# A change to a kernel

A Trainium2 kernel in raw Bass. Each change is traced through the code before it is run; then its result is given, and at the end why.

## The inputs

From the reference program:

~~~python
D_MODEL = 1024
BATCH = 1
SEQ = 512
DEPTH = 2
DEC_BATCH = 1
DEC_SEQ = 32
PAST_LEN = 1024
CHUNK = 64
Q_BLOCK = 128
MLA_HEADS = 8
MLA_D_NOPE = 64
MLA_D_ROPE = 32
MLA_D_V = 64
MLA_Q_RANK = 256
MLA_KV_RANK = 256
MLA_SCALE = (MLA_D_NOPE + MLA_D_ROPE) ** -0.5
ROPE_THETA = 10000.0
MASK_VALUE = -1e30
HG_HEADS = 4
HG_DK = 128
HG_DV = 128
LB_TINY = 1e-30
CM_CHUNK = 128
CM_GROUPS = 4
CM_WIDTH = 512
CM_GROUP_DIM = CM_WIDTH // CM_GROUPS
D_FF = -(-8 * D_MODEL // (3 * 256)) * 256
ALPHA = (2 * DEPTH) ** 0.25
BETA = (8 * DEPTH) ** -0.25
EPS = 1e-5
SPLIT_SIZES = (MLA_Q_RANK, MLA_KV_RANK, MLA_D_ROPE,
               HG_HEADS * HG_DK, HG_HEADS * HG_DK, HG_HEADS * HG_DV, HG_HEADS * HG_DV,
               CM_WIDTH, CM_WIDTH, D_MODEL, D_MODEL, D_MODEL)
D_IN = sum(SPLIT_SIZES)
kernel_name = "hybrid_mla_hgrn2_chunkmlp_stream_step"
~~~

The reference program's inputs, by name, type and shape:

~~~text
x_prompt: float32 [1, 512, 1024]
x_sample: float32 [1, 32, 1024]
cache_mla_ckv: float32 [2, 1, 1024, 256]
cache_mla_krope: float32 [2, 1, 1024, 32]
state_hgrn: float32 [2, 1, 4, 128, 128]
emb_ln_g: float32 [1024]
emb_ln_b: float32 [1024]
w_in: float32 [2, 1024, 6688]
q_norm_g: float32 [2, 256]
w_uq: float32 [2, 256, 768]
w_uk: float32 [2, 256, 8, 64]
kv_norm_g: float32 [2, 256]
w_uv: float32 [2, 256, 8, 64]
hg_lb: float32 [2, 512]
hg_norm_g: float32 [2, 4, 128]
cm_ln_g: float32 [2, 512]
cm_ln_b: float32 [2, 512]
cm_ws: float32 [2, 4, 128, 128]
cm_bs: float32 [2, 4, 128]
w_pa: float32 [2, 512, 1024]
w_pb: float32 [2, 512, 1024]
w_pc: float32 [2, 512, 1024]
w_o: float32 [2, 1024, 1024]
ln1_g: float32 [2, 1024]
ln1_b: float32 [2, 1024]
w_up: float32 [2, 1024, 5632]
w_down: float32 [2, 2816, 1024]
ln2_g: float32 [2, 1024]
ln2_b: float32 [2, 1024]
~~~

## The kernel

This version passes the check below. Parts that the changes do not touch are left out, as marked.

~~~python
from contextlib import ExitStack
import itertools
import numpy as np
import concourse.bass as bass
from concourse import mybir
F32 = mybir.dt.float32
F32R = mybir.dt.float32r
BF16 = mybir.dt.bfloat16
U8 = mybir.dt.uint8
ALU = mybir.AluOpType
ACT = mybir.ActivationFunctionType
AX = mybir.AxisListType
P = 128
DEPTH, D = 2, 1024
NP, NS = 512, 32
T = NP + NS
HALF = T // 2
PAST = 1024
KD = D // P
QR, KVR, ROPE, NOPE, HEADS, DV = 256, 256, 32, 64, 8, 64
QD = NOPE + ROPE
SCALE = QD ** -0.5
MASKED = -1e30
HH, CW, FF = 4, 512, 2816
KF = FF // P
ALPHA = (2 * DEPTH) ** 0.25
EPS = 1e-5
LB_TINY = 1e-30
POOL_LO = (1, 3, 5)
# ... lines 30 to 32 left out
RAW = 4
SLOT = 8 * P
U_CV, U_CU, U_HI, U_HF, U_HQ, U_HG, U_MC, U_CKV, U_CQ, U_KR = 0, 4, 8, 12, 16, 20, 24, 40, 42, 44
U_UV, U_MB, U_MA, U_WO, U_UP, U_DN, UNITS = 46, 48, 68, 84, 92, 136, 160
# ... lines 37 to 48 left out
ROWS_LATER, VALUES_LATER = 8, 3
# ... lines 50 to 63 left out
        return next(j for j, slot in enumerate(slots) if slot[:3] == ("part", U_MB + 1 + 5 * r, 0)) + i
# ... lines 65 to 86 left out
        slot = at_slot(r, 2)
        tensor(slot, "latent_q", r)
        other("ACT", ends[slot] + DUE["ql_out"], "ql_out", r)
        slot = at_slot(r, -5) if r else 2
# ... lines 91 to 130 left out
    for name, slot in MA_STEPS.items():
# ... lines 132 to 197 left out
        program(nc, A, OUT, ctx)
# ... lines 199 to 205 stand in the diff
    cst = sb("cst", [P, 2 * P + T + 1])
    levelmask = sb("levelmask", [P, len(LEVELS), P], U8)
    ones = sb("ones", [P, 3, P])
    vecs, vcol = sb("vecs", [64, P]), sb("vcol", [P, 64])
    pvec, pcol, lbcol, lbl = sb("pvec", [32, P]), sb("pcol", [P, 32]), sb("lbcol", [P, 4, DEPTH, HH]), sb("lbl", [P, 2, HH])
    tmp, gs = sb("tmp", [P, T]), sb("gs", [P, 2, T])
    small = sb("small", [P, 160])
    ident, upper = cst[:, 0:P], cst[:, P:2 * P]
# ... lines 214 to 219 stand in the diff
    base = nc.sbuf_base - REGION
    HR_CHUNKS = ((0, 1), (2, 3), (4,))
    H_STD, H_RSTD, L_STD, L_RSTD = 96, 116, 136, 146
    TOKENS = (0, P, 2 * P, 3 * P, T - P)
    def at_off(name, off, shape, dt=F32):
        size = 4 * int(np.prod(shape[1:]))
        assert off + size <= REGION, name
        return nc.alloc_sbuf_tensor_at(name, shape, dt, offset=base + off)
# ... lines 228 to 230 left out
    mh, ml = at_off("mh", 34816, [P, KD, T], F32R), at_off("ml", 52224, [P, KD, T], F32R)
# ... lines 232 to 238 stand in the diff
    yah, yal = at_off("yah", 17408, [P, 4, T], F32R), at_off("yal", 26112, [P, 4, T], F32R)
    Q, K, F = at_off("Q", 34816, [P, HH, T]), at_off("K", 43520, [P, HH, T]), at_off("F", 52224, [P, HH, T])
# ... lines 241 to 245 left out
    S = at_off("S", 101376, [P, 2, HH, P])
# ... lines 247 to 272 left out
    acc = [ctx.enter_context(nc.psum_tensor(f"acc{i}", [P, 1024], F32)) for i in range(2)]
# ... lines 274 to 281 left out
    for n in range(UNITS + 2):
        two = U_MB <= n < U_MA and unit_mb(n)[0] is not None
        count[n % RAW] += 32 if two else 16
        LOAD_AT.append(count[n % RAW])
    for s in range(RAW):
        PER[f"load{s}"] = count[s] - (16 if s < 2 else 0)
# ... lines 288 to 297 stand in the diff
        "f_sig": 4, "f_done": 8,
# ... lines 299 to 302 left out
        "q_tile": 8, "q_nope": 8, "q_rope": 8, "q_turned": 8, "uv_copy": 2, "uk_copy": 4, "ql_rope": 8,
# ... lines 304 to 310 stand in the diff
    used = {}
    def S_(name):
# ... lines 313 to 320 stand in the diff
        return S_(name), layer * PER[name] + (k + BEFORE.get(name, 0))
    def x_split(layer, k):
        which, k = k // KD, k % KD
        mine = [j for j in range(KD) if (j in POOL_LO) == (k in POOL_LO)]
        return at("x_lo_pool" if k in POOL_LO else "x_lo_dve", layer, len(mine) * which + mine.index(k) + 1)
    DMA_SEMS = {"mask_rows", "load0", "load1", "load2", "load3", "vec_load", "cm_load", "s_load", "s_out", "ktm_out",
                "c_load", "v_out", "xin_load", "y_out", "const_load", "xv_load"}
    tile_at, group_at = {}, {}
# ... lines 329 to 339 left out
    def tile_view(t):
        return acc[t % 2][:, :].rearrange("p (b c) -> p b c", b=2)[:, :, 0:HALF]
    def flat_view(t):
        return acc[t % 2][:, 0:T].rearrange("p (b c) -> p b c", b=2)
    def wide_group(name):
        b = group_at[name] % 4
        return ring[:, 512 * b:512 * b + T].rearrange("p (b c) -> p b c", b=2)
    def mean_view(which):
        if which:
# ... lines 349 to 358 stand in the diff
        return (pta, ptb)[e // 2 % 2][:, e % 2, 0:nk]
    def two(ap):
        return ap.rearrange("p (b c) -> p b c", b=2)
    def tile_freed(name, layer, i=0, per=0):
        t = tile_at[name]
        return at(f"tile_free{t % 2}", layer, t // 2 + 1 + (per // 2) * i)
    def tile_free(name, times=1):
        return inc(f"tile_free{tile_at[name] % 2}", times)
    def group_ready(name, layer):
        return at("group_ready", layer, group_at[name] + 1)
# ... lines 369 to 371 left out
    def group_free(name):
        return inc(f"group_free{group_at[name] % 4}")
    def gbank(name):
        return bank[group_at[name] % 4]
# ... lines 376 to 400 left out
    def _(sp):
        def load(l, n, dst, src, i=0, per=0, first=True):
# ... lines 403 to 406 left out
        for c in (0, 2):
            sp.dma_start(xin[:, c, :], x_tiles[c]).then_inc(S_(f"xin{c}_load"), 16)
        sp.dma_start(xin[96:128, 4, :], A["x_sample"].rearrange("b t d -> (b t) d")).then_inc(S_("xin4_load"), 16)
# ... lines 410 to 416 stand in the diff
# ... lines 417 to 474 left out
    def _(pe):
        ngroup = [0]
        ntile = [0]
        def group(name, layer, pro=False):
            g = ngroup[0]
            ngroup[0] += 1
            group_at[name] = g
            if not (pro and g < 4):
                if pro:
                    pe.wait_ge(S_(f"group_free{g % 4}"), g // 4)
                else:
                    pe.wait_ge(*at(f"group_free{g % 4}", layer, g // 4))
            return bank[g % 4]
        def tile(name, layer, i=0, per=0):
            t = ntile[0]
            ntile[0] += 1
            tile_at[name] = t
            pe.wait_ge(*at(f"tile_free{t % 2}", layer, t // 2 + (per // 2) * i))
# ... lines 493 to 500 stand in the diff
                    pe.wait_ge(*ready(a))
                c = off + a * kw + col
                for q, (w, x) in enumerate(((w1, hi), (w1, lo), (w2, hi))):
                    for b in range(2):
                        last = pe.matmul(dst[:, b * 512:b * 512 + HALF], w[:, c:c + P],
                                         x[:, k0 + a, b * HALF:(b + 1) * HALF],
                                         start=start and a == 0 and q == 0, stop=stop and a == ks - 1 and q == 2)
            return last
        def token_major(layer, first, name):
            dsts = None
            for n in range(4):
                unit_ready(layer, first + n)
                if dsts is None:
                    dsts = [group(f"{name}{c}", layer) for c in range(4)] + [tile(f"{name}4", layer)]
                w1, w2 = whi[n % 2], wlo[n % 2]
                for c in range(5):
                    t0 = c * P if c < 4 else T - P
# ... lines 518 to 545 left out
        ngroup[0] = 0
# ... lines 547 to 631 left out
        def spread(dst, col, r, w):
            return pe.transpose(dst[:, col:col + w], small[P - w:P, r:r + 1].broadcast_to([w, P]), ident[P - w:P, P - w:P])
# ... lines 634 to 657 left out
        def row_rstd(dst, first):
            for c, t0 in enumerate(TOKENS):
                last = spread(dst, c * P, first + c, P if c < 4 else NS)
            return last
# ... lines 662 to 788 left out
        def early_mean(layer, which, name):
            pe.wait_ge(*tile_freed(name, layer))
# ... lines 791 to 796 stand in the diff
            for c, t0 in enumerate(TOKENS):
                pe.matmul(squares[:, c:c + 1], sq[:, 0, t0:t0 + P], ones_d[:, 0:1], start=c == 0, stop=False, skip_group_check=True)
            pe.wait_ge(*at("res_s", layer, 8 * (which + 1)))
            for c, t0 in enumerate(TOKENS):
                last = pe.matmul(sums[:, c:c + 1], ysum[:, t0:t0 + P], ones_d[:, 0:1], start=c == 0, stop=True, skip_group_check=True)
            last.then_inc(*inc("group_ready"))
            pe.wait_ge(*at("ln_sq", layer, KD * (which + 1)))
# ... lines 804 to 830 stand in the diff
# ... lines 831 to 903 left out
            pe.sem_inc(*inc("group_ready"))
# ... lines 905 to 971 left out
            for k in range(KD):
# ... lines 973 to 976 left out
                else:
                    wide(dst, U_WO + k, 5, mh, ml, stop=False)
# ... lines 979 to 1004 stand in the diff
                    n = U_DN + 3 * c + j
                    unit_ready(l, n)
# ... lines 1007 to 1015 left out
            assert ntile[0] == TILES, (ntile, TILES)
        ngroup[0] = ntile[0] = 0
# ... lines 1018 to 1024 stand in the diff
                    last.then_inc(S_("y_group"), 1)
        for c in (4, 0, 1, 2, 3):
# ... lines 1027 to 1032 left out
            else:
                pe.wait_ge(S_("y_act" if c == 2 else "y_dve"), 1)
# ... lines 1035 to 1041 stand in the diff
    def _(act):
        def copy(dst, src):
            return act.activation(dst, src, ACT.Copy)
        def loaded(l, n, i=0, per=0):
            act.wait_ge(S_(f"load{n % RAW}"), l * PER[f"load{n % RAW}"] + (LOAD_AT[n] + 4 * per * i))
        def slot_free(l, n, i=0, per=0):
            act.wait_ge(*at("w_used", l, max(n - 1, 0) + per * i))
        def hi_part(l, n, i=0, per=0, times=1, width=SLOT):
# ... lines 1050 to 1059 stand in the diff
            r = raw3(n, 4, ROPE)
            w = whi[n % 2][:, 0:512].rearrange("p (k c) -> p k c", c=P)
# ... lines 1062 to 1077 left out
        def next_hi(l, n):
# ... lines 1079 to 1098 left out
        def gate(l, name, n, k):
            act.wait_ge(*used_unit(l, n))
            if k >= 2:
                act.wait_ge(*tile_freed(f"p{name}{k - 2}", l))
            act.activation(two(gs[:, k % 2, :]), tile_view(tile_at[f"g{name}{k}"]), ACT.Sigmoid).then_inc(*tile_free(f"g{name}{k}"))
# ... lines 1104 to 1137 stand in the diff
        def x_to_features(c):
            w, t0, s0 = (P, c * P, 0) if c < 4 else (NS, NP, 96)
# ... lines 1140 to 1162 left out
        for k in range(KD):
            act.wait_ge(S_("emb_ready"), k + 1)
# ... lines 1165 to 1171 stand in the diff
                if c < 4:
                    act.wait_ge(*group_ready(f"cv{c}", l))
                    act.activation(vcm[:, c, :], gbank(f"cv{c}")[:, :], ACT.Gelu).then_inc(*group_free(f"cv{c}"))
# ... lines 1175 to 1182 left out
            act.activation(small[:, 40:45], small[:, 10:20].rearrange("p (c s) -> p c s", s=2)[:, :, 1], ACT.Sqrt,
                           bias=eps).then_inc(*inc("cv_std"))
# ... lines 1185 to 1430 left out
            for k in range(KD):
                next_hi(l, U_WO + k + 1)
                if k == 0:
# ... lines 1434 to 1439 stand in the diff
                    scaled_lo(6)
# ... lines 1441 to 1478 stand in the diff
    @block.vector
    def _(dve):
        def tt(out, a, b, op):
            return dve.tensor_tensor(out, a, b, op)
        def f32(ap):
            return ap.bitcast(F32)
# ... lines 1485 to 1494 stand in the diff
            if n in (U_KR, U_KR + 1):
                dve.wait_ge(*at("w_hi", l, n + 1))
# ... lines 1497 to 1518 left out
            elif U_MA <= n < U_WO:
                lo_part(l, n, width=4 * P if unit_ma(n)[1] else SLOT)
            elif U_DN <= n < UNITS:
# ... lines 1522 to 1533 stand in the diff
                tt(two(ysum[:, :]), two(ysum[:, :]), tile_view(tile_at[name]), ALU.add).then_inc(*inc("res_s"))
            tt(two(y[:, k, :]), two(y[:, k, :]), tile_view(tile_at[name]), ALU.add).then_inc(*tile_free(name))
# ... lines 1536 to 1540 left out
        def add_to_sum(l, which, k, i):
            if i > 1:
                dve.wait_ge(*at("res_s", l, 8 * which + i - 1))
            tt(ysum[:, :], y[:, 0, :] if k == 1 else ysum[:, :], y[:, k, :], ALU.add).then_inc(*inc("res_s"))
        def early_center(l, which, k):
            if k == 0:
# ... lines 1547 to 1603 stand in the diff
        dve.memset(small[:, :], 0.0).then_inc(S_("set_a"), 1)
        for name in PRIMED["vector"]:
            dve.sem_inc(S_(name), 1)
# ... lines 1607 to 1660 left out
# ... lines 1661 to 1667 stand in the diff
            for n in range(1, 4):
                next_lo(l, n + 1)
# ... lines 1670 to 1687 left out
            def mixed(c):
                dve.wait_ge(*group_ready(f"mix{c}", l))
                w, t0 = (P, c * P) if c < 4 else (NS, NP)
# ... lines 1691 to 1706 left out
# ... lines 1707 to 1712 stand in the diff
                        dve.wait_ge(*group_ready(f"ws{g_}", l))
                        tt(wsT[:, g_, :], gbank(f"ws{g_}")[:, 0:P], upper, ALU.mult).then_inc(*group_free(f"ws{g_}"))
# ... lines 1715 to 1981 left out
            for step, *arg in merge_a_order("DVE"):
# ... lines 1983 to 1995 left out
                elif step == "merge":
# ... lines 1997 to 2001 left out
                    dve.wait_ge(*tile_freed(f"pa{k}", l))
                    dve.scalar_tensor_tensor(m[:, k, :], ga[:, k, :], 0.5, m[:, k, :], ALU.mult, ALU.add).then_inc(*inc("mrg_m"))
                elif step == "m_lo":
# ... lines 2005 to 2057 stand in the diff
    @block.gpsimd
    def _(pool):
# ... lines 2060 to 2063 left out
        def f32(ap):
            return ap.bitcast(F32)
        def layer_norm(l, which):
            for k in range(1, 7):
                pool.wait_ge(*at("ln_sq", l, KD * which + k + 1))
                passed(pool, "pool")
                if k > 1:
# ... lines 2071 to 2081 stand in the diff
                pool.dma_start(vecs[r:r + k, :], A[name].rearrange("l (k p) -> l k p", p=P)[l]).then_inc(S_("vec_load"), 16)
# ... lines 2083 to 2146 left out
~~~

## The check

Each version is built for the chip and then run in the instruction-level simulator with its race detector on. The run must end, and the outputs must be finite and agree with the reference within bounds. A version can fail by a data race, a semaphore race, a deadlock, NaN or inf, wrong values, a read of memory that it has not written, or a refusal by the build. The simulator fills memory that was never written with NaN and refuses most reads of bytes that still belong to an earlier tile.

## Change 1, to the kernel above

~~~diff
--- before.py
+++ after.py
@@ -199,7 +199,8 @@
 def program(nc, A, OUT, ctx):
     def sb(name, shape, dt=F32):
         return ctx.enter_context(nc.sbuf_tensor(name, shape, dt))
-    xh, xl = sb("xh", [P, KD, T], F32R), sb("xl", [P, KD, T], F32R)
+    xgh, xgl = sb("xh", [P, KD, T + 2], F32R), sb("xl", [P, KD, T + 2], F32R)
+    xh, xl = xgh[:, :, 2:T + 2], xgl[:, :, 2:T + 2]
     raw = [sb(f"raw{i}", [P, SLOT]) for i in range(RAW)]
     whi = [sb(f"whi{i}", [P, SLOT], F32R) for i in range(2)]
     wlo = [sb(f"wlo{i}", [P, SLOT], F32R) for i in range(2)]
@@ -214,6 +215,8 @@
     rot, late = cst[:, 2 * P:2 * P + T], cst[:, 2 * P + T:2 * P + T + 1]
     ones_d, ones_kv, ones_v = ones[:, 0, :], ones[:, 1, :], ones[:, 2, :]
     V_QG, V_KVG, V_HGG, V_L1G, V_L1B, V_L2G, V_L2B, NV = 0, 2, 4, 8, 16, 24, 32, 40
+    V_AG, V_AB = NV, NV + KD
+    UP_COL = 156
     assert DEPTH == 2
     REGION = 126592
     arena = sb("arena", [P, REGION // 4])
@@ -232,7 +235,7 @@
     sq = at_off("sq", 115328, [P, 4, T])
     hh, hl = at_off("hh", 17408, [P, KF, T], F32R), at_off("hl", 65280, [P, KF, T], F32R)
     ysum = at_off("ysum", 113152, [P, T])
-    wxh, wxl = at_off("wxh", 104448, [P, SLOT], F32R), at_off("wxl", 108544, [P, SLOT], F32R)
+    rs = at_off("rs", 124032, [P, T])
     ych, ycl = at_off("ych", 17408, [P, 4, T], F32R), at_off("ycl", 26112, [P, 4, T], F32R)
     cqh, cql = at_off("cqh", 17408, [P, 2, T], F32R), at_off("cql", 21760, [P, 2, T], F32R)
     ckvh, ckvl = at_off("ckvh", 26112, [P, 2, T], F32R), at_off("ckvl", 30464, [P, 2, T], F32R)
@@ -288,10 +291,12 @@
     PER.update({
         "tile_free0": 0, "tile_free1": 0, "group_ready": 212,
         "group_free0": 53, "group_free1": 53, "group_free2": 53, "group_free3": 53,
-        "x_hi": 16, "x_lo_pool": 2 * len(POOL_LO), "x_lo_dve": 2 * (KD - len(POOL_LO)), "ln_biased": len(POOL_LO) + KD,
-        "ln_ahead": 2, "ln_stat": 2, "ln_centered": 14, "ln_exact": 16, "ln_square": 2, "ln_var": 2, "ln_std": 2, "ln_sq": 16, "sq_sum": 12,
-        "ln_rstd": 2, "ln_scaled": 16,
-        "res_a": 16, "res_b": 16, "res_s": 16,
+        "x_hi": KD, "x_lo_pool": len(POOL_LO), "x_lo_dve": KD - len(POOL_LO), "ln_biased": KD,
+        "ln_ahead": 2, "ln_stat": 2, "ln_centered": 14, "ln_exact": 8, "ln_square": 2, "ln_var": 2, "ln_std": 2, "ln_sq": 16, "sq_sum": 12,
+        "ln_rstd": 2, "ln_scaled": 8,
+        "res_a": 8, "res_b": 8, "res_s": 16,
+        "xu_col_hi": 1, "xu_col_lo": 1, "xu_hi": KD, "xu_lo": KD, "ln_r": 1, "ln_m": 1,
+        "x_prod": KD, "x_norm": KD, "x_res": KD,
         "vec_load": 16 * 7, "cm_load": 16 * 4, "lb_done": 2,
         "cv_stats": 5, "cv_var": 5, "cv_std": 1, "cv_rstd": 1, "cv_norm": 5, "cv_gain": 5, "cv_done": 5,
         "cm_wsTs0": 1, "cm_wsTs": 1, "cm_mixed": 5, "yc_hi": 1, "yc_lo": 1,
@@ -304,7 +309,7 @@
         "a_max": 32, "a_bias": 32, "a_inv": 32, "a_prob": 32,
         "c_load": 32, "c_new": 3, "s_fill": 3, "s_fill2": 1, "s_max": 2, "s_bias": 2, "s_exp": 2, "s_inv": 2, "s_prob": 2,
         "ya_hi": 2, "ya_lo": 2, "mrg_t": 8, "mrg_m": 8, "m_hi": 8, "m_lo": 8,
-        "up_sig": KF, "h_hi": KF, "h_lo": KF,
+        "up_lin": 2 * KF, "up_sig": KF, "up_gate": KF, "up_h": KF, "h_hi": KF, "h_lo": KF,
         "v_out": 16, "mask_rows": 16 * 4,
     })
     sem = {}
@@ -313,8 +318,15 @@
         if name not in sem:
             sem[name] = ctx.enter_context(nc.semaphore(name))
         return sem[name]
+    first_layer = [True]
+    def layers():
+        for l in range(DEPTH):
+            first_layer[0] = l == 0
+            yield l
+        first_layer[0] = True
     def inc(name, times=1):
-        used[name] = used.get(name, 0) + times
+        if first_layer[0]:
+            used[name] = used.get(name, 0) + times
         return S_(name), (16 if name in DMA_SEMS else 1)
     def at(name, layer, k):
         assert k + BEFORE.get(name, 0) > 0 or isinstance(layer, int) and layer > 0, name
@@ -349,10 +361,8 @@
             return tile_view(tile_at["mean1"])
         b = group_at["mean00"] % 4
         return ring[:, 512 * b:512 * b + 1024].rearrange("p (b c) -> p b c", b=2)[:, :, 0:HALF]
-    def slot_of(n, i=1):
-        if i == 0 and n > U_UP:
-            return (wxh, wxl) if n % 2 else (whi[1], wlo[1])
-        return whi[n % 2], wlo[n % 2]
+    def up_view(t):
+        return acc[t % 2][:, 2:1022].rearrange("p (b c) -> p b c", b=2)[:, :, 0:HALF]
     def prob(e, nk):
         return (pra, prb)[e // 2 % 2][:, e % 2, 0:nk]
     def prob_rows(e, nk):
@@ -410,7 +420,7 @@
         sp.wait_ge(S_("xin3_load"), 16)
         sp.dma_start(raw3(0, 2, 512), w_in[0, :, 0:2, C_CV:C_CV + 512]).then_inc(S_("load0"), 16)
         sp.dma_start(raw3(1, 2, 512), w_in[0, :, 2:4, C_CV:C_CV + 512]).then_inc(S_("load1"), 16)
-        with sp.Fori(0, DEPTH) as l:
+        for l in layers():
             for n in range(2, 4):
                 load(l, U_CV + n, raw3(n, 2, 512), w_in[l, :, 2 * n:2 * n + 2, C_CV:C_CV + 512])
             for n in range(4):
@@ -493,8 +503,15 @@
             return acc[t % 2]
         def unit_ready(layer, n, i=0, per=0):
             pe.wait_ge(*at("w_lo", layer, n + 1 + per * i))
-        def wide(dst, n, ks, hi, lo, k0=0, start=True, stop=True, kw=P, off=0, col=0, ready=None, slot=None):
-            w1, w2 = slot or (whi[n % 2], wlo[n % 2])
+        def up_part(dst, n, k):
+            w1, w2 = whi[n % 2], wlo[n % 2]
+            for q, (wq, x) in enumerate(((w1, xgh), (w1, xgl), (w2, xgh))):
+                for at_, x0, x1 in ((0, 0, HALF + 2), (512, HALF + 2, T + 2)):
+                    last = pe.matmul(dst[:, at_:at_ + x1 - x0], wq[:, k * P:(k + 1) * P], x[:, k, x0:x1],
+                                     start=k == 0 and q == 0, stop=k == KD - 1 and q == 2)
+            return last
+        def wide(dst, n, ks, hi, lo, k0=0, start=True, stop=True, kw=P, off=0, col=0, ready=None):
+            w1, w2 = whi[n % 2], wlo[n % 2]
             last = None
             for a in range(ks):
                 if ready:
@@ -791,6 +808,34 @@
             for b in range(2):
                 g = group(f"early{which}{b}", layer)
                 pe.matmul(g[:, 0:HALF], ones_v, y[:, 0, b * HALF:(b + 1) * HALF], start=True, stop=True).then_inc(*inc("group_ready"))
+        def first_norm_squares(layer):
+            group("sums0", layer)
+            squares = group("squares0", layer)
+            pe.wait_ge(*at("sq_sum", layer, 6))
+            for c, t0 in enumerate(TOKENS):
+                pe.matmul(squares[:, c:c + 1], sq[:, 0, t0:t0 + P], ones_d[:, 0:1], start=c == 0, stop=False, skip_group_check=True)
+        def first_norm_sums(layer):
+            sums = gbank("sums0")
+            pe.wait_ge(*at("res_s", layer, 8))
+            for c, t0 in enumerate(TOKENS):
+                last = pe.matmul(sums[:, c:c + 1], ysum[:, t0:t0 + P], ones_d[:, 0:1], start=c == 0, stop=True, skip_group_check=True)
+            last.then_inc(*inc("group_ready"))
+        def first_norm_last_squares(layer):
+            squares = gbank("squares0")
+            pe.wait_ge(*at("ln_sq", layer, KD))
+            for c, t0 in enumerate(TOKENS):
+                last = pe.matmul(squares[:, c:c + 1], sq[:, 3, t0:t0 + P], ones_d[:, 0:1], start=False, stop=True, skip_group_check=True)
+            last.then_inc(*inc("group_ready"))
+        def first_norm_mean(layer, b):
+            g = group(f"mean0{b}", layer)
+            pe.matmul(g[:, 0:HALF], ones_d, ysum[:, b * HALF:(b + 1) * HALF], start=True, stop=True).then_inc(*inc("group_ready"))
+        def first_norm_rstd(layer):
+            most, rest = group("rstd0", layer), group("rest0", layer)
+            pe.wait_ge(*at("ln_rstd", layer, 1))
+            for c in range(4):
+                last = spread(most, c * P, 75 + c, P)
+            last.then_inc(*inc("group_ready"))
+            spread(rest, 0, 79, NS).then_inc(*inc("group_ready"))
         def layer_norm(layer, which):
             sums, squares = group(f"sums{which}", layer), group(f"squares{which}", layer)
             pe.wait_ge(*at("sq_sum", layer, 6 * (which + 1)))
@@ -804,27 +849,17 @@
             for c, t0 in enumerate(TOKENS):
                 last = pe.matmul(squares[:, c:c + 1], sq[:, 3, t0:t0 + P], ones_d[:, 0:1], start=False, stop=True, skip_group_check=True)
             last.then_inc(*inc("group_ready"))
-            if which:
-                dst = tile("mean1", layer)
-                for b in range(2):
-                    last = pe.matmul(dst[:, b * 512:b * 512 + HALF], ones_d, ysum[:, b * HALF:(b + 1) * HALF], start=True, stop=True)
-                last.then_inc(*inc("ln_stat"))
-                dst = tile("rstd1", layer)
-                pe.wait_ge(*at("ln_rstd", layer, 2))
-                row_rstd(dst, 75).then_inc(*inc("ln_stat"))
-                return
+            dst = tile("mean1", layer)
             for b in range(2):
-                g = group(f"mean0{b}", layer)
-                pe.matmul(g[:, 0:HALF], ones_d, ysum[:, b * HALF:(b + 1) * HALF], start=True, stop=True).then_inc(*inc("group_ready"))
-            most, rest = group("rstd0", layer), group("rest0", layer)
-            pe.wait_ge(*at("ln_rstd", layer, 1))
-            for c in range(4):
-                last = spread(most, c * P, 75 + c, P)
-            last.then_inc(*inc("group_ready"))
-            spread(rest, 0, 79, NS).then_inc(*inc("group_ready"))
+                last = pe.matmul(dst[:, b * 512:b * 512 + HALF], ones_d, ysum[:, b * HALF:(b + 1) * HALF], start=True, stop=True)
+            last.then_inc(*inc("ln_stat"))
+            dst = tile("rstd1", layer)
+            pe.wait_ge(*at("ln_rstd", layer, 2))
+            row_rstd(dst, 75).then_inc(*inc("ln_stat"))
         for name in PRIMED["tensor"]:
             pe.sem_inc(S_(name), 1)
-        with pe.Fori(0, DEPTH) as l:
+        for l in layers():
+            ngroup[0] = ntile[0] = 0
             token_major(l, U_CV, "cv")
             for k in range(4):
                 proj(l, U_CU + k, f"cu{k}")
@@ -979,26 +1014,36 @@
                     early_mean(l, 0, "wo0")
                     last = wide(dst, U_WO + k, 3, mh, ml, k0=5, off=5 * P, start=False)
                 last.then_inc(*inc("w_used"))
-            layer_norm(l, 0)
             t0 = ntile[0]
-            unit_ready(l, U_UP + 1)
-            dsts = [tile(f"up{j}", l) for j in range(2)]
-            for k in range(KD):
-                pe.wait_ge(*x_split(l, k))
-                for j in range(2):
-                    last = wide(dsts[j], U_UP + j, 1, xh, xl, k0=k, off=k * P, start=k == 0, stop=k == KD - 1, slot=slot_of(U_UP + j, 0))
+            for j in range(4):
+                unit_ready(l, U_UP + j)
+                dst = tile(f"up{j}", l)
+                if j == 0:
+                    pe.wait_ge(*at("xu_col_lo", l, 1))
+                for k in range(KD):
+                    if j == 0:
+                        pe.wait_ge(*at("xu_lo", l, k + 1))
+                    last = up_part(dst, U_UP + j, k)
                     if k == KD - 1:
                         last.then_inc(*inc("w_used"))
-            for j in range(2, 4):
-                unit_ready(l, U_UP + j)
-                dst = tile(f"up{j}", l)
-                wide(dst, U_UP + j, KD, xh, xl, slot=slot_of(U_UP + j, 0)).then_inc(*inc("w_used"))
+                    if (j, k) == (0, 0):
+                        first_norm_squares(l)
+                    elif (j, k) == (0, 2):
+                        first_norm_sums(l)
+                    elif (j, k) == (0, 4):
+                        first_norm_last_squares(l)
+                    elif (j, k) in ((0, 5), (0, 6)):
+                        first_norm_mean(l, k - 5)
+                    elif (j, k) == (1, 0):
+                        first_norm_rstd(l)
             ntile[0] = t0
             with pe.Fori(1, KF // 2) as i:
                 for j in range(4):
                     unit_ready(l, U_UP + j, i, 4)
                     dst = tile(f"up{j}", l, i, 4)
-                    wide(dst, U_UP + j, KD, xh, xl).then_inc(*inc("w_used", KF // 2 - 1))
+                    for k in range(KD):
+                        last = up_part(dst, U_UP + j, k)
+                    last.then_inc(*inc("w_used", KF // 2 - 1))
             ntile[0] = t0 + 2 * KF
             for c in range(8):
                 for j, (k0, kn) in enumerate(DOWN):
@@ -1018,7 +1063,7 @@
         rows = [group(f"yT{c}", DEPTH) for c in range(4)]
         rows.append(tile("yT4", DEPTH)[:, 0:512])
         for k in range(4):
-            pe.wait_ge(*at("ln_biased", DEPTH - 1, len(POOL_LO) + k + 1))
+            pe.wait_ge(*at("ln_biased", DEPTH - 1, k + 1))
             for c, t0 in enumerate(TOKENS):
                 last = pe.transpose(rows[c][:, k * P:(k + 1) * P], y[:, k, t0:t0 + P], ident)
                 if k == 3:
@@ -1035,7 +1080,7 @@
                 g = bank[c - 2]
             for k in range(4, KD):
                 if c == 4:
-                    pe.wait_ge(*at("ln_biased", DEPTH - 1, len(POOL_LO) + k + 1))
+                    pe.wait_ge(*at("ln_biased", DEPTH - 1, k + 1))
                 last = pe.transpose(g[:, (k - 4) * P:(k - 3) * P], y[:, k, TOKENS[c]:TOKENS[c] + P], ident)
             last.then_inc(S_("y_group"), 1)
     @block.scalar
@@ -1050,10 +1095,6 @@
             loaded(l, n, i, per)
             slot_free(l, n, i, per)
             copy(whi[n % 2][:, 0:width], raw[n % RAW][:, 0:width]).then_inc(*inc("w_hi", times))
-        def hi_first_up(l, n):
-            loaded(l, n)
-            act.wait_ge(*at("w_used", l, {1: U_WO, 2: U_UP, 3: U_UP + 2}[n - U_UP]))
-            copy(slot_of(n, 0)[0][:, :], raw[n % RAW][:, :]).then_inc(*inc("w_hi"))
         def hi_rope_key(l, n):
             loaded(l, n)
             slot_free(l, n)
@@ -1104,34 +1145,49 @@
         def early_mean(l, which):
             for b in range(2):
                 act.wait_ge(*group_ready(f"early{which}{b}", l))
-                copy(tmp[:, b * HALF:(b + 1) * HALF], gbank(f"early{which}{b}")[:, 0:HALF]).then_inc(*group_free(f"early{which}{b}"))
+                copy((gs[:, 0, :] if which else tmp[:, :])[:, b * HALF:(b + 1) * HALF], gbank(f"early{which}{b}")[:, 0:HALF]).then_inc(*group_free(f"early{which}{b}"))
         def square(l, which, k):
             act.wait_ge(*at("ln_centered", l, 7 * which + k + 1))
             if k > 2:
                 act.wait_ge(*at("sq_sum", l, 6 * which + k - 2))
             act.activation(sq[:, 1 + (k - 1) % 2 if k else 0, :], y[:, k, :], ACT.Square).then_inc(*inc("ln_sq"))
-        def layer_norm(l, which, name):
+        def gained_hi(k):
+            act.activation(xh[:, k, :], y[:, k, :], ACT.Identity, scale=vcol[:, V_L1G + k:V_L1G + k + 1]).then_inc(*inc("xu_hi"))
+        def gain_columns(l):
+            copy(xgh[:, :, 0], vcol[:, V_L1G:V_L1G + KD])
+            copy(xgh[:, :, 1], vcol[:, V_L1B:V_L1B + KD]).then_inc(*inc("xu_col_hi"))
+        def residual_of(l, k):
+            act.wait_ge(*at("x_norm", l, k + 1))
+            act.activation(y[:, k, :], y[:, k, :], ACT.Identity, bias=vcol[:, V_AB + k:V_AB + k + 1],
+                           scale=vcol[:, V_AG + k:V_AG + k + 1]).then_inc(*inc("x_res"))
+        def last_square(l, name):
             act.activation(small[:, 80:81], eps, ACT.Sqrt)
             act.wait_ge(*tile_freed(name, l))
             act.activation(sq[:, 3, :], y[:, 7, :], ACT.Square).then_inc(*inc("ln_sq"))
-            if which == 0:
-                hi_first_up(l, U_UP + 2)
+        def norm_std(l, which):
             act.wait_ge(*at("ln_var", l, which + 1))
             act.activation(small[:, 70:75], small[:, 86:91], ACT.Sqrt, bias=eps).then_inc(*inc("ln_std"))
-            if which:
-                next_hi(l, UNITS + 1)
-                act.wait_ge(*at("ln_exact", l, KD + 1))
-                copy(two(tmp[:, :]), mean_view(1)).then_inc(*tile_free("mean1"))
-            bcol = V_L2B if which else V_L1B
+        def first_norm(l):
+            last_square(l, "wo7")
+            gained_hi(7)
+            hi_part(l, U_UP + 1)
+            norm_std(l, 0)
+            act.wait_ge(*group_ready("rest0", l))
+            copy(two(rs[:, :]), wide_group("rstd0")).then_inc(*inc("ln_r"))
+            act.wait_ge(*at("ln_r", l, 1))
+            act.sem_inc(*group_free("rstd0"))
+            act.sem_inc(*group_free("rest0"))
+        def second_norm(l):
+            last_square(l, "dn7")
+            norm_std(l, 1)
+            next_hi(l, UNITS + 1)
+            act.wait_ge(*at("ln_exact", l, 1))
+            copy(two(tmp[:, :]), mean_view(1)).then_inc(*tile_free("mean1"))
             for k in range(KD):
-                act.wait_ge(*at("ln_scaled", l, KD * which + k + 1))
-                bias = vcol[:, bcol + k:bcol + k + 1]
-                if which or k in POOL_LO:
-                    act.activation(y[:, k, :], y[:, k, :], ACT.Identity, bias=bias).then_inc(*inc("ln_biased"))
-                    act.wait_ge(*at("ln_biased", l, len(POOL_LO) + k + 1 if which else POOL_LO.index(k) + 1))
-                    copy(xh[:, k, :], y[:, k, :]).then_inc(*inc("x_hi"))
-                else:
-                    act.activation(xh[:, k, :], y[:, k, :], ACT.Identity, bias=bias).then_inc(*inc("x_hi"))
+                act.wait_ge(*at("ln_scaled", l, k + 1))
+                act.activation(y[:, k, :], y[:, k, :], ACT.Identity, bias=vcol[:, V_L2B + k:V_L2B + k + 1]).then_inc(*inc("ln_biased"))
+                act.wait_ge(*at("ln_biased", l, k + 1))
+                copy(xh[:, k, :], y[:, k, :]).then_inc(*inc("x_hi"))
         eps = small[:, 95:96]
         def scaled_lo(k):
             act.activation(y[:, k, :], xl[:, k, :].bitcast(F32), ACT.Copy, scale=ALPHA).then_inc(*inc("res_a"))
@@ -1165,7 +1221,7 @@
             copy(xh[:, k, :], y[:, k, :]).then_inc(S_("x_hi"), 1)
         act.wait_ge(S_("load1"), 16)
         copy(whi[1][:, :], raw[1][:, :]).then_inc(S_("w_hi"), 1)
-        with act.Fori(0, DEPTH) as l:
+        for l in layers():
             for n in range(1, 4):
                 next_hi(l, n + 1)
             for c in range(5):
@@ -1434,6 +1490,8 @@
                     act.wait_ge(*at("m_lo", l, KD))
                 if k < 6:
                     scaled_lo(k)
+                if k == 0:
+                    gain_columns(l)
                 if k == 1:
                     early_mean(l, 0)
                 if k == 5:
@@ -1441,38 +1499,36 @@
                     scaled_lo(7)
                 for j in ((0, 1) if k == 2 else (k - 1,) if k > 2 else ()):
                     square(l, 0, j)
-            hi_first_up(l, U_UP + 1)
-            layer_norm(l, 0, "wo7")
+                for j in ((0, 1) if k == 2 else (k - 1,) if k > 2 else ()):
+                    gained_hi(j)
+            first_norm(l)
             def up_out(j, f, i, times):
-                act.wait_ge(*at("w_used", l, U_UP + j + 1 + 4 * i))
                 if j % 2 == 0:
-                    act.activation(two(gs[:, 0, :]), tile_view(tile_at[f"up{j}"]), ACT.Sigmoid).then_inc(*inc("up_sig", times))
+                    act.wait_ge(*at("up_lin", l, 2 * f + 1))
+                    act.wait_ge(*at("h_lo", l, f))
+                    act.activation(gs[:, 1, :], gs[:, 0, :], ACT.Sigmoid, bias=small[:, UP_COL + 1:UP_COL + 2]).then_inc(*inc("up_sig", times))
                 else:
-                    act.wait_ge(*tile_freed(f"up{j}", l, i, 4))
+                    act.wait_ge(*at("up_h", l, f + 1))
                     copy(hh[:, f, :], gs[:, 1, :]).then_inc(*inc("h_hi", times))
-            up_out(0, 0, 0, 1)
-            hi_first_up(l, U_UP + 3)
-            up_out(1, 0, 0, 1)
-            hi_part(l, U_UP + 4)
-            up_out(2, 1, 0, 1)
-            up_out(3, 1, 0, 1)
+            for j in range(4):
+                hi_part(l, U_UP + j + 2)
+                up_out(j, j // 2, 0, 1)
             with act.Fori(1, KF // 2) as i:
                 for j in range(4):
-                    hi_part(l, U_UP + j + 1, i, 4, KF // 2 - 1)
+                    hi_part(l, U_UP + j + 2, i, 4, KF // 2 - 1)
                     up_out(j, 2 * i + j // 2, i, KF // 2 - 1)
             for n in range(U_DN, UNITS):
                 c, j = divmod(n - U_DN, 3)
-                next_hi(l, n + 1)
+                if n > U_DN:
+                    next_hi(l, n + 1)
                 if j == 0 and c == 1:
                     early_mean(l, 1)
-                if j == 1 and c < 7:
-                    scaled_lo(c)
                 if j == 2:
-                    if c == 6:
-                        scaled_lo(7)
+                    for k in ((0, 1) if c == 0 else (c + 1,) if c < 7 else ()):
+                        residual_of(l, k)
                     for k in ((0, 1) if c == 2 else (c - 1,) if c > 2 else ()):
                         square(l, 1, k)
-            layer_norm(l, 1, "dn7")
+            second_norm(l)
         for i, c in ((0, 0), (2, 2), (4, 4), (5, 4), (7, 1), (9, 3)):
             act.wait_ge(S_("y_group"), i + 1)
             copy(yout[:, c, 512 * (i // 5):512 * (i // 5) + 512], rows_at(c, i // 5)).then_inc(S_("y_act"), 1)
@@ -1485,10 +1541,6 @@
         def lo_part(l, n, i=0, per=0, times=1, width=SLOT):
             dve.wait_ge(*at("w_hi", l, n + 1 + per * i))
             tt(wlo[n % 2][:, 0:width], raw[n % RAW][:, 0:width], f32(whi[n % 2][:, 0:width]), ALU.subtract).then_inc(*inc("w_lo", times))
-        def lo_first_up(l, n):
-            dve.wait_ge(*at("w_hi", l, n + 1))
-            hi, lo = slot_of(n, 0)
-            tt(lo[:, :], raw[n % RAW][:, :], f32(hi[:, :]), ALU.subtract).then_inc(*inc("w_lo"))
         def negated_lo(out, src, hi):
             dve.scalar_tensor_tensor(out, src, -1.0, hi, ALU.mult, ALU.subtract)
         def next_lo(l, n):
@@ -1522,12 +1574,25 @@
                 lo_part(l, n, width=DOWN[(n - U_DN) % 3][1] * P)
             else:
                 lo_part(l, n)
-        def scaled_hi(l, which, k):
-            dve.wait_ge(*at("res_a", l, KD * which + k + 1))
+        def gained_lo(l, k):
+            dve.wait_ge(*at("xu_hi", l, k + 1))
+            dve.scalar_tensor_tensor(xl[:, k, :], y[:, k, :], vcol[:, V_L1G + k:V_L1G + k + 1], f32(xh[:, k, :]),
+                                     ALU.mult, ALU.subtract).then_inc(*inc("xu_lo"))
+        def gain_columns(l):
+            dve.wait_ge(*at("xu_col_hi", l, 1))
+            tt(xgl[:, :, 0], vcol[:, V_L1G:V_L1G + KD], f32(xgh[:, :, 0]), ALU.subtract)
+            tt(xgl[:, :, 1], vcol[:, V_L1B:V_L1B + KD], f32(xgh[:, :, 1]), ALU.subtract).then_inc(*inc("xu_col_lo"))
+        def times_rstd(k):
+            tt(y[:, k, :], y[:, k, :], rs[:, :], ALU.mult).then_inc(*inc("x_prod"))
+        def less_mean(l, k):
+            dve.wait_ge(*at("x_prod", l, k + 1))
+            tt(y[:, k, :], y[:, k, :], tmp[:, :], ALU.add).then_inc(*inc("x_norm"))
+        def scaled_hi(l, k):
+            dve.wait_ge(*at("res_a", l, k + 1))
             dve.scalar_tensor_tensor(y[:, k, :], f32(xh[:, k, :]), ALPHA, y[:, k, :], ALU.mult, ALU.add).then_inc(*inc("res_b"))
         def residual(l, which, k, name, used):
             if k < 7:
-                dve.wait_ge(*at("res_b", l, KD * which + k + 1))
+                dve.wait_ge(*at("x_res" if which else "res_b", l, k + 1))
             dve.wait_ge(*used)
             if k == 7:
                 dve.wait_ge(*at("res_s", l, 8 * which + 7))
@@ -1547,57 +1612,64 @@
                 for b in range(2):
                     dve.wait_ge(*group_freed(f"early{which}{b}", l))
             if k == 7:
-                dve.wait_ge(*at("res_b", l, KD * which + 8))
-            tt(y[:, k, :], y[:, k, :], tmp[:, :], ALU.subtract).then_inc(*inc("ln_centered" if k < 7 else "ln_ahead"))
+                dve.wait_ge(*at("x_res" if which else "res_b", l, 8))
+            tt(y[:, k, :], y[:, k, :], gs[:, 0, :] if which else tmp[:, :], ALU.subtract).then_inc(*inc("ln_centered" if k < 7 else "ln_ahead"))
             if k == 7:
                 dve.wait_ge(*at("ln_ahead", l, which + 1))
                 add_to_sum(l, which, 7, 6)
-        def layer_norm(l, which, gcol, bcol):
-            def center(k):
-                if which and k == 1:
-                    dve.wait_ge(*tile_freed("mean1", l))
-                tt(two(y[:, k, :]), two(y[:, k, :]), two(tmp[:, :]) if which and k else mean_view(which), ALU.subtract).then_inc(*inc("ln_exact"))
+        def norm_sums(l, which):
             dve.wait_ge(*group_ready(f"sums{which}", l))
             dve.tensor_copy(small[:, 81:86], gbank(f"sums{which}")[:, 0:5]).then_inc(*group_free(f"sums{which}"))
             dve.wait_ge(*group_freed(f"sums{which}", l))
             tt(small[:, 81:86], small[:, 81:86], small[:, 81:86], ALU.mult).then_inc(*inc("ln_square"))
+        def norm_var(l, which):
             dve.wait_ge(*group_ready(f"squares{which}", l))
             dve.wait_ge(*at("ln_square", l, which + 1))
             tt(small[:, 86:91], gbank(f"squares{which}")[:, 0:5], small[:, 81:86], ALU.subtract).then_inc(*group_free(f"squares{which}"))
             dve.wait_ge(*group_freed(f"squares{which}", l))
             dve.sem_inc(*inc("ln_var"))
+        def norm_rstd(l, which):
             dve.wait_ge(*at("ln_std", l, which + 1))
             dve.reciprocal(small[:, 75:80], small[:, 70:75]).then_inc(*inc("ln_rstd"))
-            dve.wait_ge(*(at("ln_stat", l, 1) if which else group_ready("mean01", l)))
+        def first_norm(l):
+            norm_sums(l, 0)
+            gained_lo(l, 7)
+            lo_part(l, U_UP + 1)
+            norm_var(l, 0)
+            norm_rstd(l, 0)
+            dve.wait_ge(*group_ready("mean01", l))
+            dve.wait_ge(*at("ln_r", l, 1))
+            dve.scalar_tensor_tensor(two(tmp[:, :]), mean_view(0), -1.0, two(rs[:, :]), ALU.mult, ALU.mult).then_inc(*inc("ln_m"))
+            dve.wait_ge(*at("ln_m", l, 1))
+            for name in ("mean00", "mean01"):
+                dve.sem_inc(*group_free(name))
+        def second_norm(l):
+            def center(k):
+                if k == 1:
+                    dve.wait_ge(*tile_freed("mean1", l))
+                tt(two(y[:, k, :]), two(y[:, k, :]), two(tmp[:, :]) if k else mean_view(1), ALU.subtract).then_inc(*inc("ln_exact"))
+            norm_sums(l, 1)
+            norm_var(l, 1)
+            norm_rstd(l, 1)
+            dve.wait_ge(*at("ln_stat", l, 1))
             center(0)
-            dve.wait_ge(*(at("ln_stat", l, 2) if which else group_ready("rest0", l)))
-            rstd = flat_view(tile_at["rstd1"]) if which else wide_group("rstd0")
+            dve.wait_ge(*at("ln_stat", l, 2))
+            rstd = flat_view(tile_at["rstd1"])
             for k in range(KD):
-                if k < KD:
-                    dve.wait_ge(*at("ln_exact", l, KD * which + k + 1))
-                    ins = dve.scalar_tensor_tensor(two(y[:, k, :]), two(y[:, k, :]), vcol[:, gcol + k:gcol + k + 1], rstd, ALU.mult, ALU.mult)
-                    ins.then_inc(*inc("ln_scaled"))
+                dve.wait_ge(*at("ln_exact", l, k + 1))
+                dve.scalar_tensor_tensor(two(y[:, k, :]), two(y[:, k, :]), vcol[:, V_L2G + k:V_L2G + k + 1], rstd,
+                                         ALU.mult, ALU.mult).then_inc(*inc("ln_scaled"))
                 if k < KD - 1:
                     center(k + 1)
-                if which:
-                    if k == 7:
-                        dve.wait_ge(*at("ln_scaled", l, 2 * KD))
-                        dve.sem_inc(*tile_free("rstd1"))
-                    for j in ((k - 1,) if k < 7 else (6, 7)):
-                        if j >= 0 and j not in POOL_LO:
-                            dve.wait_ge(*at("x_hi", l, KD + j + 1))
-                            tt(xl[:, j, :], y[:, j, :], f32(xh[:, j, :]), ALU.subtract).then_inc(*inc("x_lo_dve"))
-                elif k not in POOL_LO:
-                    dve.wait_ge(*at("x_hi", l, k + 1))
-                    dve.scalar_tensor_tensor(xl[:, k, :], y[:, k, :], vcol[:, bcol + k:bcol + k + 1], f32(xh[:, k, :]),
-                                             ALU.add, ALU.subtract).then_inc(*inc("x_lo_dve"))
-                if which and k == 2:
+                if k == 7:
+                    dve.wait_ge(*at("ln_scaled", l, KD))
+                    dve.sem_inc(*tile_free("rstd1"))
+                for j in ((k - 1,) if k < 7 else (6, 7)):
+                    if j >= 0 and j not in POOL_LO:
+                        dve.wait_ge(*at("x_hi", l, j + 1))
+                        tt(xl[:, j, :], y[:, j, :], f32(xh[:, j, :]), ALU.subtract).then_inc(*inc("x_lo_dve"))
+                if k == 2:
                     next_lo(l, UNITS + 1)
-            if which == 0:
-                dve.wait_ge(*at("ln_scaled", l, KD))
-                for name in ("mean00", "mean01", "rstd0", "rest0"):
-                    dve.sem_inc(*group_free(name))
-                lo_first_up(l, U_UP + 2)
         dve.memset(ones[:, 0, :], 1.0 / D)
         dve.memset(ones[:, 1, :], 1.0 / KVR)
         dve.memset(ones[:, 2, :], 1.0 / P)
@@ -1661,7 +1733,7 @@
         tt(lbcol[:, 0, 1, :], lbcol[:, 1, 1, :], lbcol[:, 2, 1, :], ALU.mult).then_inc(S_("lb_max"), 1)
         dve.wait_ge(S_("mask_load"), 32)
         dve.tensor_copy(levelmask[:, :, :], maskin[:, :, :])
-        with dve.Fori(0, DEPTH) as l:
+        for l in layers():
             dve.wait_ge(S_("lb_max"), 4)
             dve.tensor_scalar(lbl[:, 0, :], lbcol[:, 0, l, :], -1.0, 1.0, ALU.mult, ALU.add).then_inc(*inc("lb_done"))
             dve.tensor_scalar(lbl[:, 1, :], lbcol[:, 0, l, :], LB_TINY, None, ALU.add).then_inc(*inc("lb_done"))
@@ -1707,6 +1779,7 @@
             def after_cu(k):
                 if k == 0:
                     dve.wait_ge(*group_ready("vec", l))
+                    dve.tensor_scalar(vcol[:, V_AG:V_AG + 2 * KD], gbank("vec")[:, V_L1G:V_L1G + 2 * KD], ALPHA, None, ALU.mult)
                     dve.tensor_copy(vcol[:, 0:NV], gbank("vec")[:, 0:NV]).then_inc(*group_free("vec"))
                 if k == 1:
                     for g_ in range(4):
@@ -2005,53 +2078,68 @@
                     merged_lo(*arg)
             for k in range(KD):
                 next_lo(l, U_WO + k + 1)
-                if k == 7:
-                    lo_first_up(l, U_UP + 1)
-                elif k < 6:
-                    scaled_hi(l, 0, k)
+                if k < 6:
+                    scaled_hi(l, k)
                 if k == 1:
+                    gain_columns(l)
                     early_center(l, 0, 0)
-                elif k == 5:
-                    scaled_hi(l, 0, 6)
-                    scaled_hi(l, 0, 7)
+                for j in {3: (0, 1), 4: (2,), 5: (3,), 6: (4,), 7: (5, 6)}.get(k, ()):
+                    gained_lo(l, j)
+                if k == 5:
+                    scaled_hi(l, 6)
+                    scaled_hi(l, 7)
                 elif k == 6:
                     early_center(l, 0, 7)
                 residual(l, 0, k, f"wo{k}", used_unit(l, U_WO + k))
-            layer_norm(l, 0, V_L1G, V_L1B)
+            first_norm(l)
+            def up_normalised(j, f, i, times):
+                t, col = tile_at[f"up{j}"], UP_COL + 2 * (j % 2)
+                dst = gs[:, j % 2, :]
+                dve.wait_ge(*at("w_used", l, U_UP + j + 1 + 4 * i))
+                dve.tensor_copy(small[:, col:col + 2], acc[t % 2][:, 0:2])
+                if j % 2:
+                    dve.wait_ge(*at("up_gate", l, f + 1))
+                tt(two(dst), up_view(t), two(rs[:, :]), ALU.mult).then_inc(*tile_free(f"up{j}", times))
+                dve.wait_ge(*tile_freed(f"up{j}", l, i, 4))
+                dve.scalar_tensor_tensor(dst, tmp[:, :], small[:, col:col + 1], dst, ALU.mult, ALU.add).then_inc(*inc("up_lin", times))
+                if j % 2:
+                    dve.wait_ge(*at("up_lin", l, 2 * f + 2))
+                    dve.scalar_tensor_tensor(gs[:, 1, :], gs[:, 1, :], small[:, col + 1:col + 2], gs[:, 0, :],
+                                             ALU.add, ALU.mult).then_inc(*inc("up_h", times))
             def up_out(j, f, i, times):
                 if j % 2 == 0:
                     dve.wait_ge(*at("up_sig", l, f + 1))
-                    dve.wait_ge(*at("h_lo", l, f))
-                    tt(two(gs[:, 1, :]), two(gs[:, 0, :]), tile_view(tile_at[f"up{j}"]), ALU.mult).then_inc(*tile_free(f"up{j}", times))
+                    dve.scalar_tensor_tensor(gs[:, 0, :], gs[:, 0, :], small[:, UP_COL + 1:UP_COL + 2], gs[:, 1, :],
+                                             ALU.add, ALU.mult).then_inc(*inc("up_gate", times))
                 else:
-                    dve.wait_ge(*tile_freed(f"up{j - 1}", l, i, 4))
-                    dve.wait_ge(*at("w_used", l, U_UP + j + 1 + 4 * i))
-                    tt(two(gs[:, 1, :]), two(gs[:, 1, :]), tile_view(tile_at[f"up{j}"]), ALU.mult).then_inc(*tile_free(f"up{j}", times))
-                    dve.wait_ge(*tile_freed(f"up{j}", l, i, 4))
                     dve.wait_ge(*at("h_hi", l, f + 1))
                     tt(hl[:, f, :], gs[:, 1, :], f32(hh[:, f, :]), ALU.subtract).then_inc(*inc("h_lo", times))
-            up_out(0, 0, 0, 1)
-            lo_first_up(l, U_UP + 3)
-            up_out(1, 0, 0, 1)
-            lo_part(l, U_UP + 4)
-            up_out(2, 1, 0, 1)
-            up_out(3, 1, 0, 1)
+            for j in range(4):
+                up_normalised(j, j // 2, 0, 1)
+                lo_part(l, U_UP + j + 2)
+                up_out(j, j // 2, 0, 1)
             with dve.Fori(1, KF // 2) as i:
                 for j in range(4):
-                    lo_part(l, U_UP + j + 1, i, 4, KF // 2 - 1)
+                    up_normalised(j, 2 * i + j // 2, i, KF // 2 - 1)
+                    lo_part(l, U_UP + j + 2, i, 4, KF // 2 - 1)
                     up_out(j, 2 * i + j // 2, i, KF // 2 - 1)
             for c in range(8):
+                ahead = (0, 1) if c == 0 else (c + 1,) if c < 7 else ()
                 for j in range(3):
-                    if j == 1 and c < 7:
-                        scaled_hi(l, 1, c)
-                    next_lo(l, U_DN + 3 * c + j + 1)
+                    if j == 0:
+                        for k in ahead:
+                            times_rstd(k)
+                    if j == 1:
+                        for k in ahead:
+                            less_mean(l, k)
+                    if (c, j) != (0, 0):
+                        next_lo(l, U_DN + 3 * c + j + 1)
                     if (c, j) == (1, 2):
                         early_center(l, 1, 0)
                     if (c, j) == (6, 2):
-                        scaled_hi(l, 1, 7)
                         early_center(l, 1, 7)
                 residual(l, 1, c, f"dn{c}", used_unit(l, U_DN + 3 * c + 2))
-            layer_norm(l, 1, V_L2G, V_L2B)
+            second_norm(l)
         for i, c in ((1, 1), (3, 3), (6, 0), (8, 2)):
             dve.wait_ge(S_("y_group"), i + 1)
             dve.tensor_copy(yout[:, c, 512 * (i // 5):512 * (i // 5) + 512], rows_at(c, i // 5)).then_inc(S_("y_dve"), 1)
@@ -2071,11 +2159,11 @@
                     pool.wait_ge(*at("sq_sum", l, 6 * which + k - 1))
                     passed(pool, "pool")
                 pool.tensor_tensor(sq[:, 0, :], sq[:, 1 + (k - 1) % 2, :], sq[:, 0, :], ALU.add).then_inc(*inc("sq_sum"))
-            for k in POOL_LO:
-                pool.wait_ge(*at("x_hi", l, KD * which + k + 1))
+            for k in POOL_LO if which else ():
+                pool.wait_ge(*at("x_hi", l, k + 1))
                 passed(pool, "pool")
                 pool.tensor_tensor(xl[:, k, :], y[:, k, :], f32(xh[:, k, :]), ALU.subtract).then_inc(*inc("x_lo_pool"))
-        with pool.Fori(0, DEPTH) as l:
+        for l in layers():
             rows_ = ((V_QG, "q_norm_g", 2), (V_KVG, "kv_norm_g", 2), (V_L1G, "ln1_g", 8), (V_L1B, "ln1_b", 8),
                      (V_L2G, "ln2_g", 8), (V_L2B, "ln2_b", 8))
             for r, name, k in rows_:
~~~

### Trace

1. Inventory of the hunks, in order.
- `xgh`, `xgl` become [P, 8, 546], and `xh`, `xl` are views from column 2.
- New `V_AG`/`V_AB` (vcol 40..55) and `UP_COL` = 156.
- `rs` at arena offset 124032 replaces `wxh`/`wxl`.
- `PER` changes, with new semaphores `xu_*`, `ln_r`, `ln_m`, `x_prod`, `x_norm`, `x_res`, `up_lin`, `up_gate`, `up_h`.
- `layers()` unrolls the layer loop on every engine.
- `up_view`, `up_part`.
- PE interleaves the first norm into up0 and up1.
- ACT: `gained_hi`, `gain_columns`, `residual_of`, new `up_out`.
- DVE: `gained_lo`, `first_norm`, `second_norm`, `up_normalised`, new down loop.
- The vec copy adds a scaled copy. Pool drops its `xl` work for norm 0.

2. Space. `rs` takes 4·544 = 2176 bytes, so 124032+2176 = 126208 ≤ 126592. `sq` ends at 115328+8704 = 124032, and `hl` ends at 113152, where `ysum` starts. No printed live buffer overlaps. The printed `sb` tensors: x 34944, raw 16384, whi/wlo 16384, arena 126592, cst 3204, ones 1536, vecs and vcol 768, pvec/pcol/lbcol/lbl 800, tmp and gs 6528, small 640, in all 207780 bytes. `levelmask` adds 128 bytes per level. Of about 208 KiB usable, about 5,000 bytes remain before it; `LEVELS` is left out, but about seven levels take 896. The change grew this by 128 bytes.

3. Shape of the up product. `up_part` writes 274 columns at 0 and 272 at 512, each inside a bank (limit 512 fp32). `up_view` takes 2:1022, which splits into runs starting at 2 and 512, 272 columns each: exactly the tokens. Columns 0 and 1 hold W·g and W·b. `start` fires once per bank, at k=0, q=0. The interleaved groups go to ring banks, so their clears of written-bits do not touch `acc`.

4. Algebra. `tmp` = −mean·rs, `dst` = up·rs + tmp·(W·g), and W·b is added as the sigmoid bias and inside the next operation. That equals W·((y−mean)·rs·g + b). The residual is ((y·rs)+tmp)·ALPHA·g + ALPHA·b, from vcol 40..47 and 48..55. `tensor_scalar(..., ALPHA, None, mult)` over PSUM columns 8..23 fills those 16 before ACT needs them. The values agree.

5. Does `gained_lo(5)`, `gained_lo(6)` before `residual(7)` deadlock? It needs `xu_hi` ≥ 7, so `square(6)` with `ln_centered` ≥ 7. The centring lines are left out, but `residual` at k=7 waits `res_s` ≥ 7, and `add_to_sum(l, which, 7, 6)` before residual 6 is the sixth increment, so the seventh is chunk 6, added within residual 6. ACT at k=7 first runs `next_hi(U_UP)`, which of PE's units needs only wo6. No cycle.

6. Overwriting `xh[j]` and `xl[j]` while they are read? `scaled_hi(j)` reads `xh` before the residual and centring of j, and ACT writes only after `ln_centered`. `scaled_lo(j)` precedes through `res_a`. Chunk 7 waits `tile_freed("wo7")`. Earlier PE reads ended before wo units were counted.

7. PE first norm. DVE `norm_sums` needs sums0, sent after (0,2), whose matmuls need only `xu_lo` ≥ 3. `gained_lo(7)` then frees (0,7). squares0 is sent after (0,4), means after (0,5) and (0,6). rstd0 comes after (1,0), which needs `w_lo` for U_UP+1; DVE runs `lo_part(l, U_UP + 1)` before waiting for `ln_std`. ACT runs `hi_part(U_UP+1)` before `ln_var`, with `w_used` ≥ U_UP. rstd0 and rest0 reuse the banks of sums0 and squares0, both freed by DVE. ACT frees them after `ln_r`, when its copy is complete. DVE waits `ln_r` before reading `rs`. The chain closes.

8. Weight stream. The first trip makes units U_UP+2..5; trips i=1..10 make U_UP+6..45, the last being U_DN+1; the down loop skips its first `next_hi`/`next_lo` and starts at U_DN+2. No unit is doubled or lost. U_DN+1 is now split at full width; if its load is narrower (`DOWN` is left out), the columns past it hold older bytes of the same `raw` slot, written before and unused by its matmul. At i=10, j=3 `slot_free` asks for all up units, and PE's last one needs only work already issued at j=1.

9. Up loop, f=0. DVE copies small 156:158, then tt into gs0 frees up0; the wait on `tile_freed` covers the copy, since the VectorE queue is a strict FIFO. The stt raises `up_lin` to 1. ACT waits 2f+1 and `h_lo` (f=0, primed as the earlier wait with the same value requires), then writes gs1. DVE waits `up_sig`, forms gs0 and raises `up_gate`. Odd: it waits `up_gate` before writing gs1, waits `up_lin` 2f+2 before rereading it, and `up_h` releases ACT. `h_hi` precedes both `hl` and the next overwrite of gs0. Small 156:158 is rewritten only after `up_sig`. Middle trip i=5: f=10 and 11, `up_lin` 21..24. Last: f=21, `up_lin` 44 = 2·KF.

10. The Trainium skill's VectorE page says a same-engine statistic read as a scalar operand by the next op is stale without a semaphore. Each such read here has one: `tile_freed` for `small[:, col]`, `up_lin` or `up_sig` for the second column.

11. Down loop. c=0: `times_rstd(0,1)`, `less_mean` waits `x_prod`, ACT `residual_of` waits `x_norm`, and residual 0 waits `x_res` ≥ 1, supplied at ACT's c=0, j=2. c=6: chunk 7 reaches `x_res` = 8 before `early_center(l, 1, 7)`, and ACT issues `residual_of(7)` before `square(5)`. The early mean now sits in gs0, whose last up-phase reader finished before `h_lo` reached 22; `tmp` is still live then, and ACT refills it only after `ln_exact` ≥ 1.

12. Counters. x_prod, x_norm, x_res, ln_exact and ln_scaled are 8 per layer; res_a and res_b are 8. `x_split` halves its period: 3 Pool and 5 DVE increments per layer, matching norm 1 only. Its remaining callers and `BEFORE` are left out. `layers()` counts only layer 0 and restores the flag; PE resets `ngroup` and `ntile` each layer. Whether the semaphore total stays inside the 256 on the core, of which some are reserved, cannot be formed from the printed lines.

13. Weighing. No fault is found. The riskiest new access is the reuse of gs0/gs1 and small 156..159 between ACT and DVE, closed by `dve.wait_ge(*at("up_sig", l, f + 1))` and `dve.wait_ge(*at("up_gate", l, f + 1))`. Remaining doubt lies in left-out lines. The forecast is that the version will pass.

Verdict before the run: it passes the check (chance of passing: 77 in 100).

### Result

The version passed the check. It also gave the right result on a Trainium2 chip.

## Why change 1 passed

A near version failed with a data race:

~~~text
RaceCondition: Single-core race (core 0)
WRITE(gs) without proper synchronization with prior op READ(gs) which is DVE instruction #644, but this WRITE is only synchronized with DVE instructions through #642.
Prior Instruction I-17638 : DVE TensorScalarPtr wait:S[up_sig]>=1 out=[dt.float32@gs_set:[[1088, 128], [1, 544]]] in=[dt.float32@gs_set:[[1088, 128], [1, 544]], dt.float32@small_set+157:[[160, 128], [1, 1]], dt.float32@gs_set+544:[[1088, 128], [1, 544]]] op0=AluOpType.add reverse0=False op1=AluOpType.mult reverse1=False apply_transpose=False is_tensor_scalar_addr=False is_scalar_tensor_tensor=True is_tensor_tensor_scan=False negate_second_output=False  update:S[up_gate]++1
[cut]
~~~

From that version to this one:

~~~diff
--- before.py
+++ after.py
@@ -2098,9 +2098,10 @@
                 dve.wait_ge(*at("w_used", l, U_UP + j + 1 + 4 * i))
                 dve.tensor_copy(small[:, col:col + 2], acc[t % 2][:, 0:2])
+                if j % 2:
+                    dve.wait_ge(*at("up_gate", l, f + 1))
                 tt(two(dst), up_view(t), two(rs[:, :]), ALU.mult).then_inc(*tile_free(f"up{j}", times))
                 dve.wait_ge(*tile_freed(f"up{j}", l, i, 4))
                 dve.scalar_tensor_tensor(dst, tmp[:, :], small[:, col:col + 1], dst, ALU.mult, ALU.add).then_inc(*inc("up_lin", times))
                 if j % 2:
-                    dve.wait_ge(*at("up_gate", l, f + 1))
                     dve.wait_ge(*at("up_lin", l, 2 * f + 2))
                     dve.scalar_tensor_tensor(gs[:, 1, :], gs[:, 1, :], small[:, col + 1:col + 2], gs[:, 0, :],
~~~

The place most likely to break is gs half 1. ACT writes the sigmoid there, and the DVE gate product in `up_out` reads it (`gs[:, 0, :]`, `small` column 157 and `gs[:, 1, :]`). Next, `up_normalised` for j=1 overwrites half 1 with `tt(two(dst), up_view(t), two(rs[:, :]), ALU.mult)`. Both instructions are on DVE, and queue order alone does not satisfy the checker.

The line that keeps it right is `dve.wait_ge(*at("up_gate", l, f + 1))`, placed ahead of that `tt`. The gate product raises `up_gate`, so its read has ended before the overwrite.

The near version waited only after the `tt` and the `tmp` product. Its message names the gate product: DVE #644, `wait:S[up_sig]>=1`, reading `gs_set+544`, `update:S[up_gate]++1`. The WRITE was ordered only through #642. The writing instruction is cut from the message; it is likely the j=1 `tt`, the first write of that half after the gate. Half 0 needs no such line: the even `tt` comes after the `h_hi` wait, and ACT raises `h_hi` only after `up_h`.

The deciding rule, that a write after a read on this engine needs proper synchronization and not queue order alone, comes from the message. The skill page measures only stale reads after writes on that engine. What the near version does on a chip is not run.

The trace in hindsight. The forecast was right. Step 9 decided it: "it waits `up_gate` before writing gs1" is exactly the order that the near version lacks, and step 13 ranks that reuse as the riskiest and quotes the line.

Step 9 excuses the `small` copy by the strict FIFO; the firmer ground is that the product waits on a completion increment of the later `tt`. Steps resting on left-out lines include 2 (number of `LEVELS`), 5 (the centring and sum lines), 8 (the part widths in `DOWN`), 9 (the priming of `h_lo`) and 12 (`BEFORE`, other callers of `x_split`, the semaphore total). The pass settles that the build fits in space and semaphores and that the counters agree.

To carry over. When one engine reuses a scratch buffer in place, check that the wait on its last reader stands before the first overwrite, not merely before the later reread, even when reader and writer share the VectorE queue.
